# A change to a kernel

A Trainium2 kernel in Tile. Each change is traced through the code before it is run; then its result is given, and at the end why.

## The inputs

From the reference program:

~~~python
D_MODEL = 1024
BATCH = 1
SEQ = 256
DEPTH = 2
CHUNK = 64
Q_BLOCK = 128
LRU_WIDTH = 256
LRU_HEADS = 4
LRU_HEAD_DIM = LRU_WIDTH // LRU_HEADS
CONV_WIDTH = 4
LRU_C = 8.0
SG_WIDTH = 256
SG_GROUPS = 4
SG_GROUP_DIM = SG_WIDTH // SG_GROUPS
SG_LEN = 128
ATTN_HEADS = 4
ATTN_QK_DIM = 64
ATTN_V_DIM = 2 * ATTN_QK_DIM
ATTN_QK_TOTAL = ATTN_HEADS * 2 * ATTN_QK_DIM
ATTN_WIDTH = ATTN_HEADS * ATTN_V_DIM
N_BUCKETS = 32
MAX_DISTANCE = 2048
N_BRANCH = 3
FFN_HIDDEN = -(-8 * D_MODEL // (3 * 256)) * 256
EPS = 1e-6
_IN_SIZES = (LRU_WIDTH, LRU_WIDTH, SG_WIDTH, SG_WIDTH, ATTN_QK_TOTAL, ATTN_QK_TOTAL, ATTN_WIDTH, N_BRANCH * D_MODEL)
IN_COLS = sum(_IN_SIZES)
IN_SPLITS = tuple(int(s) for s in np.cumsum(_IN_SIZES)[:-1])
kernel_name = "hybrid_rglru_sgu_diffattn_trunk"
_first_inputs = setup_inputs
_narrow_inputs = setup_inputs
~~~

The reference program's inputs, by name, type and shape:

~~~text
x: float32 [1, 256, 1024]
ln1_g: float32 [2, 1024]
w_in: float32 [2, 1024, 5632]
b_gate: float32 [2, 3072]
conv_w: float32 [2, 4, 256]
conv_b: float32 [2, 256]
lru_wa: float32 [2, 4, 64, 64]
lru_ba: float32 [2, 256]
lru_wi: float32 [2, 4, 64, 64]
lru_bi: float32 [2, 256]
lru_lambda: float32 [2, 256]
sg_ln_g: float32 [2, 256]
sg_ln_b: float32 [2, 256]
sg_w: float32 [2, 4, 128, 128]
sg_b: float32 [2, 4, 128]
q_norm_g: float32 [2, 64]
k_norm_g: float32 [2, 64]
lambda_q1: float32 [2, 64]
lambda_k1: float32 [2, 64]
lambda_q2: float32 [2, 64]
lambda_k2: float32 [2, 64]
subln_g: float32 [2, 128]
rel_bias: float32 [32, 4]
w_pa: float32 [2, 256, 1024]
w_pb: float32 [2, 256, 1024]
w_pc: float32 [2, 512, 1024]
w_o: float32 [2, 1024, 1024]
ln2_g: float32 [2, 1024]
w_ff_gate: float32 [2, 1024, 2816]
w_ff_up: float32 [2, 1024, 2816]
w_ff_down: float32 [2, 2816, 1024]
~~~

## The kernel

This version passes the check below. Parts that the changes do not touch are left out, as marked.

~~~python
import math
from contextlib import ExitStack
import numpy as np
import concourse.bass as bass
import concourse.tile as tile
from concourse import mybir
from concourse._compat import with_exitstack
from concourse.masks import make_identity
F32 = mybir.dt.float32
F32R = mybir.dt.float32r
AF = mybir.ActivationFunctionType
ALU = mybir.AluOpType
AX = mybir.AxisListType
PSUM = bass.MemoryType.PSUM
P = 128
D = 1024
S = 256
NR = S // P
DEPTH = 2
LRU = 256
SGW = 256
NG = 4
H = 4
DK = 64
DV = 128
FFN = 2816
CONV = 4
EPS = 1e-6
NBUCK = 32
MAXDIST = 2048
MASKED = -1e30
NW = 512
C_XG, C_UV, C_Q, C_K, C_V, C_GATE = 0, 1, 2, 3, 4, 5
NREL = S + P
STAGES = 6
RING = 5
LAST = 4
R_CONV, R_CB, R_BA, R_BI, R_LAM, R_SGB, R_QG, R_KG, R_SUB, R_END = (
    0, 16, 20, 24, 28, 32, 40, 42, 44, 46)
def bucket(rel):
    half = NBUCK // 2
    exact = half // 2
    n = abs(rel)
    if n >= exact:
        big = exact
        step = MAXDIST // exact
        while big < half - 1 and n ** (half - exact) * 1 >= (exact ** (half - exact)) * step ** (big + 1 - exact):
            big += 1
        n = big
    return n + (half if rel > 0 else 0)
def bucket_onehot():
    out = np.zeros((NBUCK, NREL), np.float32)
    for j in range(NREL - 1):
        out[bucket(j - (S - 1)), j] = 1.0
    return out
class Flow:
    def __init__(self):
        self.tasks = []
    def add(self, gen, wait=0):
        task = [wait, gen]
        self.tasks.append(task)
        return task
    def _advance(self, task):
        try:
            task[0] = next(task[1]) or 1
        except StopIteration:
            self.tasks.remove(task)
    def tick(self):
        for task in list(self.tasks):
            task[0] -= 1
            if task[0] <= 0:
                self._advance(task)
    def start(self, gen):
        self._advance(self.add(gen))
    def finish(self, *tasks):
        for task in tasks:
            while any(t is task for t in self.tasks):
                self._advance(task)
@with_exitstack
def trunk(ctx: ExitStack, tc: tile.TileContext, a: dict, onehot: bass.AP, out: bass.AP):
    nc = tc.nc
    def pool(name, bufs, **kw):
        return ctx.enter_context(tc.tile_pool(name=name, bufs=bufs, **kw))
    const = pool("const", 1)
    lay = pool("lay", 1)
    ring = pool("ring", 1)
    act = pool("act", 8)
    work = pool("work", 1)
    small = pool("small", 2)
    psum = pool("psum", 1, space=PSUM)
    dram = pool("dram", 1, space=bass.MemoryType.DRAM)
    flow = Flow()
    turn = {"acc": 0, "tp": 0}
    def acc_bank():
        b = turn["acc"]
        turn["acc"] = (b + 1) % 4
        return psum.tile([P, NW], F32, tag=f"b{b}", name="acc")
    def tp_bank(b=None):
        if b is None:
            b = turn["tp"]
            turn["tp"] = (b + 1) % 4
        return psum.tile([P, NW], F32, tag=f"b{4 + b}", name="tp")
    def rows(w, k0, k, c0, c1):
        return w[k0 * P:(k0 + k) * P, c0:c1].rearrange("(k p) n -> p k n", p=P)
    nfull = FFN // NW
    rest = FFN - nfull * NW
    nk_down = FFN // P
    gates_order = [(0, 0), (1, 0), (2, 0), (0, 1), "merge0", (1, 1), (2, 1), "merge1"]
    def plan(l):
        def cols(w, c, n=4):
            return [[(0, NW, rows(w, 2 * u, 2, c * NW, (c + 1) * NW))] for u in range(n)]
        w_in, wd = a["w_in"][l], a["w_ff_down"][l]
        res = []
        for c in (C_XG, C_UV, C_Q, C_K, C_V):
            res += cols(w_in, c)
        for g in gates_order:
            if isinstance(g, tuple):
                res += cols(w_in, C_GATE + 2 * g[0] + g[1])
            else:
                n = int(g[-1])
                res += cols(a["w_pa"][l], n, 1) + cols(a["w_pb"][l], n, 1) + cols(a["w_pc"][l], n, 2)
        for n in range(2):
            res += cols(a["w_o"][l], n)
        for c in range(nfull + 1):
            if c < nfull:
                res += cols(a["w_ff_gate"][l], c) + cols(a["w_ff_up"][l], c)
            else:
                lo, hi = c * NW, FFN
                res += [[(0, rest, rows(a["w_ff_gate"][l], 2 * u, 2, lo, hi)),
                         (rest, 2 * rest, rows(a["w_ff_up"][l], 2 * u, 2, lo, hi))] for u in range(4)]
            if c:
                res += [[(0, D, wd[k * P:(k + 1) * P, :].unsqueeze(1))] for k in range(4 * c - 4, 4 * c)]
        res += [[(0, D, wd[k * P:(k + 1) * P, :].unsqueeze(1))] for k in range(4 * nfull, nk_down)]
        return res
    units = [u for l in range(DEPTH) for u in plan(l)]
    staged, made = [], []
    state = {"taken": 0, "atom": 0}
    freed = []
    def load():
        i = len(staged)
        parts = units[i]
        n = parts[-1][1]
        st = ring.tile([P, 1024 // n, n], F32, tag=f"st{i % STAGES}", name="st")
        for lo, hi, src in parts:
            if i == 0:
                for k in range(1024 // n):
                    nc.sync.dma_start(st[:, k:k + 1, lo:hi], src[:, k:k + 1, :])
            else:
                state["load"] = nc.sync.dma_start(st[:, :, lo:hi], src).ins
        staged.append(st)
    def make():
        for _ in making():
            pass
    def making():
        i = len(made)
        st = staged[i]
        staged[i] = None
        wh = ring.tile(list(st.shape), F32R, tag=f"wh{i % RING}", name="wh")
        wl = ring.tile(list(st.shape), F32R, tag=f"wl{i % RING}", name="wl")
        made.append((wh, wl))
        for k in range(st.shape[1]) if i == 0 else (slice(None),):
            state["wh"] = nc.scalar.activation(wh[:, k], st[:, k], AF.Copy).ins
            state["wl"] = nc.vector.tensor_tensor(wl[:, k], st[:, k], wh[:, k].bitcast(F32), ALU.subtract).ins
            yield
        if len(staged) < len(units):
            load()
    def pump(most):
        if state["atom"] in (3, 4):
            with tc.issue_after(state["start"]):
                make()
            return
        free = sum(1 for t in freed if t <= state["atom"] - 2)
        while most and len(made) < len(units) and len(made) - free < RING:
            make()
            most -= 1
    def take():
        i = state["taken"]
        while len(made) <= i:
            make()
        state["taken"] += 1
        w = made[i]
        made[i] = None
        return w
    def release():
        freed.append(state["atom"])
    def atom_done():
        state["atom"] += 1
        pump(1)
        flow.tick()
    def products(acc, lhs, k, w, kk, cols, first, last):
        (ah, al), (wh, wl) = lhs, w
        nc.tensor.matmul(acc, ah[:, k, :], wh[:, kk, cols], start=first, stop=False)
        nc.tensor.matmul(acc, ah[:, k, :], wl[:, kk, cols], start=False, stop=False)
        state["pe"] = nc.tensor.matmul(acc, al[:, k, :], wh[:, kk, cols], start=False, stop=last).ins
    def project(sets, nunits, acc):
        for u in range(nunits):
            w = take()
            for r in range(NR):
                for kk in range(2):
                    k = 2 * u + kk
                    products(acc[r], sets[r][k // 4], k % 4, w, kk, slice(0, NW),
                             k == 0, k == 2 * nunits - 1)
                if r == NR - 1:
                    release()
                atom_done()
    def accs():
        return [acc_bank() for _ in range(NR)]
    def act_pair():
        ah = act.tile([P, 4, P], F32R, tag="ah", name="ah")
        al = act.tile([P, 4, P], F32R, tag="al", name="al")
        return ah, al
    def transpose(tp, src, k, at=0):
        for j in range(k):
            nc.tensor.transpose(tp[:, (at + j) * P:(at + j + 1) * P], src[:, j * P:(j + 1) * P], ident)
    def split(ps, k, scale=None):
        ah, al = act_pair()
        h_, l_ = (t[:, :k, :].rearrange("p k n -> p (k n)") for t in (ah, al))
        if scale is None:
            nc.scalar.activation(h_, ps[:, :k * P], AF.Copy)
            nc.vector.tensor_tensor(l_, ps[:, :k * P], h_.bitcast(F32), ALU.subtract)
        else:
            nc.scalar.activation(h_, ps[:, :k * P], AF.Copy, scale=scale)
            nc.vector.scalar_tensor_tensor(l_, ps[:, :k * P], scale, h_.bitcast(F32), ALU.mult, ALU.subtract)
        return ah, al
    def split_by_tile(ps, scales):
        ah, al = act_pair()
        for j in range(4):
            last = nc.scalar.activation(ah[:, j, :], ps[:, j * P:(j + 1) * P], AF.Copy, scale=scales[:, j:j + 1])
        for j in range(4):
            nc.vector.scalar_tensor_tensor(al[:, j, :], ps[:, j * P:(j + 1) * P], scales[:, j:j + 1],
                                           ah[:, j, :].bitcast(F32), ALU.mult, ALU.subtract)
        return (ah, al), last.ins
    def rsqrt_mean(out_, sums, n, width):
        nc.gpsimd.tensor_scalar(out_, sums, 1.0 / n, EPS, ALU.mult, ALU.add)
        nc.gpsimd.tensor_tensor(out_, out_, mhalf[:, :width], ALU.pow)
    class Norm:
        def __init__(self, i):
            self.gain = gain0 if i == 0 else gains[:, 8 * i:8 * i + 8]
            self.sq = [small.tile([P, 2], F32, tag=f"nsq{r}", name="nsq") for r in range(NR)]
            self.rstd = [small.tile([P, 1], F32, tag=f"rstd{r}", name="rstd") for r in range(NR)]
            self.sets = [[None, None] for _ in range(NR)]
        def operand(self, r, n):
            tp = tp_bank()
            transpose(tp, xs[r][:, n * NW:(n + 1) * NW], 4)
            self.sets[r][n], self.last = split_by_tile(tp, self.gain[:, 4 * n:4 * n + 4])
        def square(self, r, n):
            junk = work.tile([P, NW], mybir.dt.bfloat16, tag="junk", name="junk")
            nc.scalar.activation(junk, xs[r][:, n * NW:(n + 1) * NW], AF.Square,
                                 accum_out=self.sq[r][:, n:n + 1])
            if n == 1:
                t = small.tile([P, 1], F32, tag=f"nss{r}", name="nss")
                nc.gpsimd.tensor_tensor(t, self.sq[r][:, 0:1], self.sq[r][:, 1:2], ALU.add)
                rsqrt_mean(self.rstd[r], t, D, 1)
        def halves(self, n):
            for r in range(NR):
                self.operand(r, n)
                yield 1
            for r in range(NR):
                self.square(r, n)
                yield 1
    xs = [const.tile([P, D], F32, name=f"x{r}") for r in range(NR)]
    ident = const.tile([P, P], F32, name="ident")
    mhalf = const.tile([P, 8], F32, name="mhalf")
    grows = const.tile([2 * DEPTH * 8, P], F32, name="grows")
    gains = const.tile([P, 2 * DEPTH * 8], F32, name="gains")
    grow0 = const.tile([8, P], F32, name="grow0")
    gain0 = const.tile([P, 8], F32, name="gain0")
    vrows = const.tile([R_END, P], F32, name="vrows")
    lqk = const.tile([P, 4, DEPTH * DK], F32, name="lqk")
    relb = const.tile([NBUCK, H], F32, name="relb")
    oneh = const.tile([NBUCK, NREL], F32, name="oneh")
    vecs = const.tile([P, R_END], F32, name="vecs")
    c4 = const.tile([P, 4], F32, name="c4")
    cqz = const.tile([P, DEPTH, 2], F32, name="cqz")
    subv = const.tile([P, DEPTH], F32, name="subv")
    neglam = const.tile([P, DEPTH], F32, name="neglam")
    btile = const.tile([P, H, S], F32, name="btile")
    def lam_init(l):
        return 0.8 - 0.6 * math.exp(-0.3 * l)
    def load_x(r, n):
        nc.sync.dma_start(xs[r][:, n * NW:(n + 1) * NW], a["x"][0, r * P:(r + 1) * P, n * NW:(n + 1) * NW])
    def load_rows(some):
        for row, key, pat, kw in some:
            src = a[key].rearrange(pat, **kw) if pat else a[key]
            for c in range(P // src.shape[1]):
                nc.sync.dma_start(vrows[row:row + src.shape[0], c * src.shape[1]:(c + 1) * src.shape[1]], src)
    vectors = [
        (R_CONV, "conv_w", "l w (t p) -> (l w t) p", dict(p=P)),
# ... lines 289 to 292 left out
        (R_SGB, "sg_b", "l g p -> (l g) p", {}),
        (R_SUB, "subln_g", None, {}),
        (R_QG, "q_norm_g", None, {}),
        (R_KG, "k_norm_g", None, {}),
    ]
    def load_tables():
        nc.gpsimd.dma_start(relb, a["rel_bias"])
        nc.gpsimd.dma_start(oneh, onehot)
        for i, key in enumerate(("lambda_q1", "lambda_k1", "lambda_q2", "lambda_k2")):
            src = a[key].rearrange("(o l) d -> o (l d)", o=1)
            nc.gpsimd.dma_start(lqk[:, i, :], src.to_broadcast([P, DEPTH * DK]))
    def constants():
        tp = tp_bank()
        nc.tensor.transpose(tp[:, :R_END], vrows, ident[:R_END, :R_END])
        nc.vector.tensor_copy(vecs, tp[:, :R_END])
        sp = const.tile([P, 6, 4], F32, name="sp")
        e, w, w2, pp, y = (sp[:, i, :] for i in range(5))
        lam = vecs[:, R_LAM:R_LAM + 4]
        nc.scalar.activation(e, lam, AF.Abs)
        nc.scalar.activation(e, e, AF.Exp, scale=-1.0)
        yield 1
        nc.vector.tensor_scalar(w, e, 2.0, None, ALU.add)
        nc.vector.reciprocal(w, w)
        nc.vector.tensor_tensor(w, w, e, ALU.mult)
        nc.vector.tensor_tensor(w2, w, w, ALU.mult)
        nc.vector.tensor_scalar(pp, w2, 1.0 / 19.0, None, ALU.mult)
        for k in range(8, 0, -1):
            nc.vector.scalar_tensor_tensor(pp, pp, 1.0 / (2 * k + 1), w2, ALU.add, ALU.mult)
# ... lines 321 to 325 left out
        for c in range(2):
            o = slice(c * DK, (c + 1) * DK)
            nc.vector.scalar_tensor_tensor(cqz[o, :, c], vecs[o, R_QG:R_QG + DEPTH], DK ** -0.5,
                                           vecs[o, R_KG:R_KG + DEPTH], ALU.mult, ALU.mult)
        for l in range(DEPTH):
            nc.vector.tensor_scalar(subv[:, l:l + 1], vecs[:, R_SUB + l:R_SUB + l + 1],
                                    1.0 - lam_init(l), None, ALU.mult)
        tp = tp_bank()
        nc.tensor.matmul(tp[:H, :NREL], relb, oneh, start=True, stop=True)
        brow = const.tile([H, NREL], F32, name="brow")
        nc.vector.tensor_copy(brow, tp[:H, :NREL])
        row = dram.tile([1, H * NREL], F32, name="brow_dram")
        scr = dram.tile([P, H, NREL], F32, name="bscr")
        with tc.issue_after(state["load"]):
            nc.sync.dma_start(row.rearrange("o (h n) -> (o h) n", h=H), brow)
        yield 4
        with tc.issue_after(state["load"]):
            nc.sync.dma_start(scr.rearrange("p h n -> p (h n)"), row.to_broadcast([P, H * NREL]))
        yield 4
        with tc.issue_after(state["load"]):
            for p0, n in ((0, S - 64), (64, S)):
                skew = bass.AP(scr.tensor, scr.offset + P - 1 + p0 * (H * NREL - 1),
                               [[H * NREL - 1, 64], [NREL, H], [1, n]])
                nc.sync.dma_start(btile[p0:p0 + 64, :, 0:n], skew)
        yield 4
        dots = const.tile([P, 2, DEPTH], F32, name="dots")
        for i in range(2):
            nc.vector.tensor_tensor(lqk[:, 2 * i, :], lqk[:, 2 * i, :], lqk[:, 2 * i + 1, :], ALU.mult)
            nc.vector.tensor_reduce(dots[:, i, :], lqk[:, 2 * i, :].rearrange("p (l d) -> p l d", l=DEPTH),
                                    AX.X, ALU.add)
        nc.scalar.activation(dots, dots, AF.Exp)
        yield 1
        for l in range(DEPTH):
            nc.vector.scalar_tensor_tensor(neglam[:, l:l + 1], dots[:, 1, l:l + 1], -lam_init(l),
                                           dots[:, 0, l:l + 1], ALU.add, ALU.subtract)
        yield 4
        ng = 2 * DEPTH * 8
        tp = tp_bank()
        nc.tensor.transpose(tp[:, :ng], grows, ident[:ng, :ng])
        nc.vector.tensor_copy(gains, tp[:, :ng])
    def layer_operands(l, dma):
        bd = lay.tile([P, 2, 2, P], F32, tag="bd", name="bd")
# ... lines 368 to 373 left out
        lngb = lay.tile([P, 2, SGW], F32, tag="lngb", name="lngb")
        for m, key in enumerate(("sg_ln_g", "sg_ln_b")):
            nc.sync.dma_start(lngb[:, m, :], a[key][l:l + 1, :].to_broadcast([P, SGW]))
        sgw = lay.tile([P, NG, P], F32, tag="sgw", name="sgw")
        dma.dma_start(sgw, a["sg_w"][l].rearrange("g t s -> t g s"))
        return bd, lngb, sgw
    def t2k(name):
        return work.tile([P, NW], F32, tag="t2k", bufs=8, name=name)
    def vec(row):
        return vecs[:, row:row + 1]
    def rglru(l, acc, rstd, bd, ysets):
        two = dict(t=2)
        xa_n = []
        for r in range(NR):
            t = work.tile([P, NW], F32, tag="nat", bufs=2, name="xan")
# ... lines 389 to 391 left out
        xaT = work.tile([P, 2, S + CONV - 1], F32, tag="xaT", name="xaT")
# ... lines 393 to 430 left out
        nc.scalar.activation(ga_, g_r, AF.Exp, scale=-1.0)
        nc.scalar.activation(gw, g_r, AF.Exp, scale=-2.0)
# ... lines 433 to 440 left out
        nc.scalar.activation(gq, gq, AF.Tanh, scale=math.sqrt(2.0 / math.pi))
        nc.scalar.activation(gw, gw, AF.Sqrt, scale=0.25)
# ... lines 443 to 457 left out
    def spatial(l, acc, rstd, lngb, sgw, ysets):
        u_n = work.tile([P, NR, SGW], F32, tag="u", name="u")
        v_n = work.tile([P, NR, SGW], F32, tag="vsg", name="vsg")
# ... lines 461 to 465 left out
        for r in range(NR):
            st = small.tile([P, 6], F32, tag="bnst", name="bnst")
            mv = small.tile([P, 2], F32, tag="bnmv", name="bnmv")
            rv = small.tile([P, 1], F32, tag="bnrv", name="bnrv")
# ... lines 470 to 475 left out
        tp = tp_bank()
        for g in range(NG):
            nc.tensor.transpose(tp[:, g * P:(g + 1) * P], sgw[:, g, :], ident)
        wsT = lay.tile([P, NG, P], F32, tag="wsT", name="wsT")
# ... lines 480 to 490 left out
        tp = tp_bank().rearrange("p (r g c) -> p r g c", r=NR, g=NG)
# ... lines 492 to 501 left out
        tp = tp_bank()
# ... lines 503 to 510 left out
    def normed(acc, rstd, res):
        rrs = []
        for r in range(NR):
            sq = work.tile([P, NW], F32, tag="sq", bufs=2, name="sq")
            nc.scalar.activation(sq, acc[r], AF.Square, scale=rstd[r])
            ss = small.tile([P, 8], F32, tag="ss8", name="ss8")
            nc.vector.tensor_reduce(ss, sq.rearrange("p (g d) -> p g d", d=DK), AX.X, ALU.add)
            rr = small.tile([P, 8], F32, tag="rr8", name="rr8")
# ... lines 519 to 523 left out
        for r in range(NR):
            t = work.tile([P, NW], F32, tag="nat", bufs=2, name="qkn")
# ... lines 526 to 531 left out
    def queries(l, acc, rstd, qz):
        q_n = []
        yield from normed(acc, rstd, q_n)
        for r in range(NR):
            tp = tp_bank()
            transpose(tp, q_n[r], 4)
            qz[r] = work.tile([P, 2, H, P], F32, tag="qz", bufs=2, name="qz")
            for c in range(2):
                nc.scalar.activation(qz[r][:, c], tp.rearrange("p (h s) -> p h s", h=H), AF.Copy,
                                     scale=cqz[:, l, c:c + 1])
            yield 1
    def keys(acc, rstd, kT):
        k_n = []
        yield from normed(acc, rstd, k_n)
        for r in range(NR):
            tp = tp_bank()
            transpose(tp, k_n[r], 4)
            nc.vector.tensor_copy(kT[:, :, r * P:(r + 1) * P], tp.rearrange("p (h s) -> p h s", h=H))
            yield 1
    def attention(l, qz, kT, vv, ysets):
# ... lines 552 to 554 left out
        def scores(i):
# ... lines 556 to 558 left out
            st = work.tile([P, 2, S], F32, tag="s", bufs=3, name="s")
            nm = small.tile([P, 2], F32, tag="nm", bufs=3, name="nm")
            ss = small.tile([P, 2], F32, tag="ssum", bufs=3, name="ssum")
# ... lines 562 to 569 left out
        def differ(i):
            r, h = heads[i]
            nk = (r + 1) * P
            st, ss = live[i]
            if h == 0:
                rec[r] = small.tile([P, H, 2], F32, tag="rec", name="rec")
            nc.vector.reciprocal(rec[r][:, h, :], ss)
            nr = small.tile([P, 1], F32, tag="nratio", name="nratio")
            nc.vector.scalar_tensor_tensor(nr, rec[r][:, h, 1:2], neglam[:, l:l + 1], ss[:, 0:1],
                                           ALU.mult, ALU.mult)
            nc.vector.scalar_tensor_tensor(st[:, 0, :nk], st[:, 1, :nk], nr, st[:, 0, :nk], ALU.mult, ALU.add)
        def turned(i):
            r, h = heads[i]
            st, _ = live[i]
            ta = tp_bank(3)
            transpose(ta, st[:, 0, :], r + 1)
            at = work.tile([P, 2, P], F32, tag="at", bufs=2, name="at")
            nc.scalar.activation(at[:, :r + 1, :], ta[:, :(r + 1) * P].rearrange("p (j s) -> p j s", s=P), AF.Copy)
            live[i] = at
        def values(i):
            r, h = heads[i]
            if h == 0:
                o_ps[r] = tp_bank(0)
            at = live.pop(i)
            for j in range(r + 1):
                nc.tensor.matmul(o_ps[r][:, h * DV:(h + 1) * DV], at[:, j, :], vv[j][:, h * DV:(h + 1) * DV],
                                 start=(j == 0), stop=(j == r))
        def finish(r):
            o = work.tile([P, H, DV], F32, tag="o", bufs=2, name="o")
            nc.vector.tensor_tensor(o, o_ps[r].rearrange("p (h e) -> p h e", h=H),
                                    rec[r][:, :, 0:1].to_broadcast([P, H, DV]), ALU.mult)
            sq = work.tile([P, NW], F32, tag="sq", bufs=2, name="sqo")
            nc.scalar.activation(sq, o.rearrange("p h e -> p (h e)"), AF.Square)
            yield 1
            ss = small.tile([P, H], F32, tag="sso", name="sso")
            nc.vector.tensor_reduce(ss, sq.rearrange("p (h e) -> p h e", h=H), AX.X, ALU.add)
            ro = small.tile([P, H], F32, tag="ro", name="ro")
            rsqrt_mean(ro, ss, DV, H)
            yield 2
            nc.vector.tensor_tensor(o, o, ro.unsqueeze(2).to_broadcast([P, H, DV]), ALU.mult)
            yield 1
            tp = tp_bank(3)
            transpose(tp, o.rearrange("p h e -> p (h e)"), 4)
            ysets[r][1] = split(tp, 4, subv[:, l:l + 1])
        n = len(heads)
        for i in range(n + 4):
            if i >= 4 and heads[i - 4][1] == H - 1:
                flow.start(finish(heads[i - 4][0]))
            if 0 <= i - 3 < n:
                values(i - 3)
# ... lines 620 to 626 left out
    def layer(l, norm1, operands):
        rstd = norm1.rstd
        bd, lngb, sgw = operands
        ysets = [[act_pair(), None] for _ in range(NR)]
        qz, vv = [None] * NR, []
        kT = work.tile([P, H, S], F32, tag="kT", name="kT")
        def win_chunk():
            acc = accs()
            project(norm1.sets, 4, acc)
            return acc
        def copy_v(acc):
            for r in range(NR):
                t = work.tile([P, NW], F32, tag="vv", bufs=2, name="vv")
                nc.scalar.activation(t, acc[r], AF.Copy, scale=rstd[r])
                vv.append(t)
            yield 1
        acc = win_chunk()
        ta = flow.add(rglru(l, acc, rstd, bd, ysets))
        if l == 0:
            flow.add(constants())
        acc = win_chunk()
        tb = flow.add(spatial(l, acc, rstd, lngb, sgw, ysets))
        acc = win_chunk()
        tq = flow.add(queries(l, acc, rstd, qz))
        acc = win_chunk()
        tk = flow.add(keys(acc, rstd, kT))
        acc = win_chunk()
        tv = flow.add(copy_v(acc))
        flow.tick()
        flow.finish(tv)
        flow.finish(ta, tb, tq, tk)
        flow.add(attention(l, qz, kT, vv, ysets))
        tg = {}
        merged = [None, None]
        def gate(b, n, bg, acc):
            for r in range(NR):
                t = t2k("tg")
                nc.vector.scalar_tensor_tensor(t, acc[r], rstd[r], bg, ALU.mult, ALU.add)
                nc.scalar.activation(t, t, AF.Tanh, scale=0.5)
                tg[b, n, r] = t
            yield 1
        def weigh(b, n, acc):
            for r in range(NR):
                g = tg.pop((b, n, r))
                m = merged[r][:, n * NW:(n + 1) * NW]
                nc.vector.scalar_tensor_tensor(g if b else m, g, 1.0, acc[r], ALU.add, ALU.mult)
                if b:
                    eng = nc.vector if n and b == 2 else nc.gpsimd
                    eng.tensor_tensor(m, m, g, ALU.add)
            yield 1
        msets = [[None, None] for _ in range(NR)]
        def merged_operand(n):
            for r in range(NR):
                tp = tp_bank()
                transpose(tp, merged[r][:, n * NW:(n + 1) * NW], 4)
                msets[r][n] = split(tp, 4)
                yield 1
        def merge(n):
            for b in range(3):
# ... lines 686 to 688 left out
                for u in range(nu):
                    w = take()
                    for r in range(NR):
                        for kk in range(2):
                            products(acc[r], ysets[r][b // 2], k0 + 2 * u + kk, w, kk, slice(0, NW),
                                     u == 0 and kk == 0, u == nu - 1 and kk == 1)
                        if r == NR - 1:
                            release()
                        atom_done()
                flow.add(weigh(b, n, acc))
                if n == 1 and b == 0:
                    flow.add(merged_operand(0), 1)
        bgs = {}
        def bias_load(g):
            bg = work.tile([P, NW], F32, tag="bg", bufs=2, name="bg")
            c0 = g[0] * D + g[1] * NW
            nc.gpsimd.dma_start(bg, a["b_gate"][l:l + 1, c0:c0 + NW].to_broadcast([P, NW]))
            bgs[g] = bg
        order = [g for g in gates_order if isinstance(g, tuple)]
        for r in range(NR):
            merged[r] = work.tile([P, D], F32, tag="merged", bufs=2, name="merged")
        bias_load(order[0])
        for g in gates_order:
            if isinstance(g, tuple):
                i = order.index(g)
                if i + 1 < len(order):
                    bias_load(order[i + 1])
                flow.add(gate(*g, bgs.pop(g), win_chunk()))
            else:
                flow.finish(*list(flow.tasks))
                merge(int(g[-1]))
        norm2 = Norm(2 * l + 1)
        def residual(n, acc):
            for r in range(NR):
                xh = xs[r][:, n * NW:(n + 1) * NW]
                nc.vector.scalar_tensor_tensor(xh, acc[r], 0.5, xh, ALU.mult, ALU.add)
            yield 1
            yield from norm2.halves(n)
        flow.tick()
        flow.add(merged_operand(1), 1)
        for n in range(2):
            acc = accs()
            project(msets, 4, acc)
            flow.add(residual(n, acc))
        nxt = Norm(2 * (l + 1)) if l + 1 < DEPTH else None
        rstd2 = norm2.rstd
        hsets = {}
        def hidden(c, sg, us, w, banks):
            for r in range(NR):
                nc.vector.scalar_tensor_tensor(sg[r][:, :w], us[r], rstd2[r], sg[r][:, :w], ALU.mult, ALU.mult)
            yield 1
            for r in range(NR):
                tp = tp_bank(banks[r])
                transpose(tp, sg[r], w // P)
                hsets[c, r] = split(tp, w // P)
                yield 1
        def silu(gs, w, sg):
            for r in range(NR):
                t = t2k("sg")
                nc.scalar.activation(t[:, :w], gs[r], AF.Silu, scale=rstd2[r])
                sg.append(t)
            yield 1
        def gate_up(c):
            sg = []
            if c < nfull:
                ga = accs() if c == 0 else [tp_bank(0), tp_bank(1)]
                project(norm2.sets, 4, ga)
                ts = flow.add(silu(ga, NW, sg))
                ua = accs() if c == 0 else [tp_bank(2), tp_bank(3)]
                project(norm2.sets, 4, ua)
                flow.finish(ts)
                return flow.add(hidden(c, sg, ua, NW, (0, 1) if c else (2, 3)))
            ga = [tp_bank(0), tp_bank(1)]
            project(norm2.sets, 4, ga)
            flow.finish(flow.add(silu([t[:, :rest] for t in ga], rest, sg)))
            return flow.add(hidden(c, sg, [t[:, rest:] for t in ga], rest, (2, 3)))
        downs = {}
        def down(k, w, r, n):
            products(downs[r, n], hsets[k // 4, r], k % 4, w, 0, slice(n * NW, (n + 1) * NW),
                     k == 0, k == nk_down - 1)
        def down_units(ks):
            if not downs:
                for n in range(2):
                    for r in range(NR):
                        downs[r, n] = acc_bank()
            for k in ks:
                w = take()
                for n in range(2):
                    for r in range(NR):
                        down(k, w, r, n)
                    if n == 1:
                        release()
                    atom_done()
        def last_units(ks):
            ws = [take() for k in ks]
            for n in range(2):
                if nxt is None:
                    for r in range(NR):
                        for k, w in zip(ks, ws):
                            down(k, w, r, n)
                        atom_done()
                        xh = xs[r][:, n * NW:(n + 1) * NW]
                        nc.vector.tensor_tensor(xh, xh, downs[r, n], ALU.add)
                        nc.sync.dma_start(out[0, r * P:(r + 1) * P, n * NW:(n + 1) * NW], xh)
                else:
                    for k, w in zip(ks, ws):
                        for r in range(NR):
                            down(k, w, r, n)
                        if n == 1:
                            release()
                        atom_done()
                    flow.add(added(n))
        def added(n):
            for r in range(NR):
                xh = xs[r][:, n * NW:(n + 1) * NW]
                nc.vector.tensor_tensor(xh, xh, downs[r, n], ALU.add)
            yield 1
            yield from nxt.halves(n)
        for c in range(nfull + 1):
            th = gate_up(c)
            if 1 <= c < nfull:
                down_units(range(4 * c - 4, 4 * c))
                flow.finish(th)
        ks = list(range(4 * nfull - 4, nk_down))
        down_units(ks[:-LAST])
        flow.finish(th)
        if nxt is not None:
            ops = layer_operands(l + 1, nc.sync)
        last_units(ks[-LAST:])
        if nxt is None:
            return None
        return nxt, ops
    def gain_rows(i):
        return a["ln2_g" if i % 2 else "ln1_g"][i // 2].rearrange("(k p) -> k p", p=P)
    def first_halves():
        for r in range(NR):
            with tc.issue_after(state["pe"]):
                norm.operand(r, 1)
            state["start"] = norm.last
            yield 1
        with tc.issue_after(norm.last):
            for n in range(2):
                for r in range(NR):
                    norm.square(r, n)
        yield 1
    with tc.manual_schedule():
        load_x(0, 0)
        nc.sync.dma_start(grow0, gain_rows(0))
        load()
        load_x(1, 0)
        load()
        load_x(0, 1)
        load_x(1, 1)
        load()
        load()
        nc.gpsimd.memset(mhalf, -0.5)
        make_identity(nc, ident)
        nc.scalar.activation(mhalf[:, 0:1], mhalf[:, 0:1], AF.Copy)
        nc.gpsimd.memset(btile[0:64, :, S - 64:S], MASKED)
        tp = tp_bank()
        nc.tensor.transpose(tp[:, :8], grow0, ident[:8, :8])
        nc.vector.tensor_copy(gain0, tp[:, :8])
        load_rows(vectors[:6])
        norm = Norm(0)
        first = making()
        next(first)
        norm.operand(0, 0)
        list(first)
        norm.operand(1, 0)
        load_rows(vectors[6:])
        make()
    operands = layer_operands(0, nc.gpsimd)
    load_tables()
    for i in range(2 * DEPTH):
        nc.gpsimd.dma_start(grows[8 * i:8 * i + 8, :], gain_rows(i))
    flow.add(first_halves(), 1)
    res = norm, operands
    for l in range(DEPTH):
        res = layer(l, *res)
_INS = ["x", "ln1_g", "w_in", "b_gate", "conv_w", "conv_b", "lru_wa", "lru_ba", "lru_wi", "lru_bi",
        "lru_lambda", "sg_ln_g", "sg_ln_b", "sg_w", "sg_b", "q_norm_g", "k_norm_g", "lambda_q1",
        "lambda_k1", "lambda_q2", "lambda_k2", "subln_g", "rel_bias", "w_pa", "w_pb", "w_pc", "w_o",
        "ln2_g", "w_ff_gate", "w_ff_up", "w_ff_down"]
def kernel(**inputs):
    import concourse.bacc as bacc
    from concourse.bass_utils import run_bass_kernel_spmd
    nc = bacc.Bacc("TRN2", target_bir_lowering=False, num_devices=1)
    arrays, aps = {}, {}
    def given(name, arr):
        arrays[f"in_{name}_dram"] = arr
        return nc.dram_tensor(f"in_{name}_dram", arr.shape, mybir.dt.from_np(arr.dtype),
                              kind="ExternalInput").ap()
# ... lines 881 to 883 left out
    out = nc.dram_tensor("out_0_dram", (1, S, D), F32, kind="ExternalOutput").ap()
    with tile.TileContext(nc) as tc:
        trunk(tc, aps, onehot, out)
    r = run_bass_kernel_spmd(nc, [arrays], core_ids=[0])
    return r.results[0]["out_0_dram"]
~~~

## The check

Each version is built for the chip and then run in the instruction-level simulator with its race detector on. The run must end, and the outputs must be finite and agree with the reference within bounds. A version can fail by a data race, a semaphore race, a deadlock, NaN or inf, wrong values, a read of memory that it has not written, or a refusal by the build. The simulator fills memory that was never written with NaN and refuses most reads of bytes that still belong to an earlier tile. Tile gives a tile its slot at its first write; tiles of one tag take their slots in the order in which the code first writes them, while other ready work may be reordered; a deadlock over slots is found when the kernel is built.

## Change 1, to the kernel above

~~~diff
--- before.py
+++ after.py
@@ -33,7 +33,9 @@
 C_XG, C_UV, C_Q, C_K, C_V, C_GATE = 0, 1, 2, 3, 4, 5
 NREL = S + P
 STAGES = 6
+AHEAD = 5
 RING = 5
+SEVEN = (1, 3)
 LAST = 4
 R_CONV, R_CB, R_BA, R_BI, R_LAM, R_SGB, R_QG, R_KG, R_SUB, R_END = (
     0, 16, 20, 24, 28, 32, 40, 42, 44, 46)
@@ -85,6 +87,7 @@
     lay = pool("lay", 1)
     ring = pool("ring", 1)
     act = pool("act", 8)
+    sums = pool("sums", 3)
     work = pool("work", 1)
     small = pool("small", 2)
     psum = pool("psum", 1, space=PSUM)
@@ -106,55 +109,113 @@
     rest = FFN - nfull * NW
     nk_down = FFN // P
     gates_order = [(0, 0), (1, 0), (2, 0), (0, 1), "merge0", (1, 1), (2, 1), "merge1"]
+    loads, cuts = [], []
+    def unit(parts, slot=None):
+        loads.append((slot, parts))
+        return len(loads) - 1
     def plan(l):
+        def cut(parts):
+            cuts.append((unit(parts), []))
         def cols(w, c, n=4):
-            return [[(0, NW, rows(w, 2 * u, 2, c * NW, (c + 1) * NW))] for u in range(n)]
+            for u in range(n):
+                cut([(0, NW, rows(w, 2 * u, 2, c * NW, (c + 1) * NW))])
+        def down_cut(k):
+            cut([(0, D, wd[k * P:(k + 1) * P, :].unsqueeze(1))])
+        def seven(c):
+            def half(w, kh):
+                return [rows(w, 4 * kh + 2 * u, 2, c * NW, (c + 1) * NW) for u in range(2)]
+            b11, b21 = (half(a["w_ff_gate"][l], kh) for kh in range(2))
+            b12, b22 = (half(a["w_ff_up"][l], kh) for kh in range(2))
+            ks = iter(range(4 * c - 4, 4 * c))
+            x = [unit([(0, NW, b11[u])], "merged") for u in range(2)]
+            y = [unit([(0, NW, b12[u])], "qz") for u in range(2)]
+            cuts.extend((x[u], [(x[u], b12[u]), (y[u], b22[u])]) for u in range(2))
+            for u in range(2):
+                cut([(0, NW, b21[u])])
+            down_cut(next(ks))
+            cuts.extend((x[u], [(x[u], b22[u])]) for u in range(2))
+            down_cut(next(ks))
+            down_cut(next(ks))
+            cuts.extend((x[u], [(x[u], b21[u])]) for u in range(2))
+            for u in range(2):
+                cut([(0, NW, b22[u])])
+            cuts.extend((y[u], []) for u in range(2))
+            down_cut(next(ks))
+            cuts.extend((x[u], []) for u in range(2))
         w_in, wd = a["w_in"][l], a["w_ff_down"][l]
-        res = []
         for c in (C_XG, C_UV, C_Q, C_K, C_V):
-            res += cols(w_in, c)
+            cols(w_in, c)
         for g in gates_order:
             if isinstance(g, tuple):
-                res += cols(w_in, C_GATE + 2 * g[0] + g[1])
+                cols(w_in, C_GATE + 2 * g[0] + g[1])
             else:
                 n = int(g[-1])
-                res += cols(a["w_pa"][l], n, 1) + cols(a["w_pb"][l], n, 1) + cols(a["w_pc"][l], n, 2)
+                cols(a["w_pa"][l], n, 1)
+                cols(a["w_pb"][l], n, 1)
+                cols(a["w_pc"][l], n, 2)
         for n in range(2):
-            res += cols(a["w_o"][l], n)
+            cols(a["w_o"][l], n)
         for c in range(nfull + 1):
+            if c in SEVEN:
+                seven(c)
+                continue
             if c < nfull:
-                res += cols(a["w_ff_gate"][l], c) + cols(a["w_ff_up"][l], c)
+                cols(a["w_ff_gate"][l], c)
+                cols(a["w_ff_up"][l], c)
             else:
                 lo, hi = c * NW, FFN
-                res += [[(0, rest, rows(a["w_ff_gate"][l], 2 * u, 2, lo, hi)),
-                         (rest, 2 * rest, rows(a["w_ff_up"][l], 2 * u, 2, lo, hi))] for u in range(4)]
+                for u in range(4):
+                    cut([(0, rest, rows(a["w_ff_gate"][l], 2 * u, 2, lo, hi)),
+                         (rest, 2 * rest, rows(a["w_ff_up"][l], 2 * u, 2, lo, hi))])
             if c:
-                res += [[(0, D, wd[k * P:(k + 1) * P, :].unsqueeze(1))] for k in range(4 * c - 4, 4 * c)]
-        res += [[(0, D, wd[k * P:(k + 1) * P, :].unsqueeze(1))] for k in range(4 * nfull, nk_down)]
-        return res
-    units = [u for l in range(DEPTH) for u in plan(l)]
-    staged, made = [], []
-    state = {"taken": 0, "atom": 0}
+                for k in range(4 * c - 4, 4 * c):
+                    down_cut(k)
+        for k in range(4 * nfull, nk_down):
+            down_cut(k)
+    for l in range(DEPTH):
+        plan(l)
+    last_cut = {i: n for n, (i, _) in enumerate(cuts)}
+    staged, made = {}, []
+    state = {"taken": 0, "atom": 0, "loads": 0, "ring": 0, "out": 0}
     freed = []
     def load():
-        i = len(staged)
-        parts = units[i]
-        n = parts[-1][1]
-        st = ring.tile([P, 1024 // n, n], F32, tag=f"st{i % STAGES}", name="st")
-        for lo, hi, src in parts:
-            if i == 0:
-                for k in range(1024 // n):
-                    nc.sync.dma_start(st[:, k:k + 1, lo:hi], src[:, k:k + 1, :])
+        while state["loads"] < len(loads):
+            i = state["loads"]
+            slot, parts = loads[i]
+            n = parts[-1][1]
+            if slot is None:
+                if state["out"] == AHEAD:
+                    return
+                tag = f"st{state['ring'] % STAGES}"
+                state["ring"] += 1
+                state["out"] += 1
             else:
-                state["load"] = nc.sync.dma_start(st[:, :, lo:hi], src).ins
-        staged.append(st)
+                tag = slot
+                if sum(loads[j][0] == slot for j in staged) == 2:
+                    return
+            state["loads"] += 1
+            if slot is None:
+                st = ring.tile([P, 1024 // n, n], F32, tag=tag, name="st")
+            else:
+                st = work.tile([P, 1024 // n, n], F32, tag=tag, bufs=2, name="st")
+            for lo, hi, src in parts:
+                if i == 0:
+                    for k in range(1024 // n):
+                        nc.sync.dma_start(st[:, k:k + 1, lo:hi], src[:, k:k + 1, :])
+                else:
+                    state["load"] = nc.sync.dma_start(st[:, :, lo:hi], src).ins
+            staged[i] = st
+            if slot is None:
+                return
     def make():
         for _ in making():
             pass
     def making():
         i = len(made)
-        st = staged[i]
-        staged[i] = None
+        j, adds = cuts[i]
+        while j not in staged:
+            load()
+        st = staged[j]
         wh = ring.tile(list(st.shape), F32R, tag=f"wh{i % RING}", name="wh")
         wl = ring.tile(list(st.shape), F32R, tag=f"wl{i % RING}", name="wl")
         made.append((wh, wl))
@@ -162,15 +223,19 @@
             state["wh"] = nc.scalar.activation(wh[:, k], st[:, k], AF.Copy).ins
             state["wl"] = nc.vector.tensor_tensor(wl[:, k], st[:, k], wh[:, k].bitcast(F32), ALU.subtract).ins
             yield
-        if len(staged) < len(units):
-            load()
+        for m, src in adds:
+            nc.gpsimd.dma_start(staged[m], src, accum_op=ALU.add)
+        if last_cut[j] == i:
+            del staged[j]
+            state["out"] -= loads[j][0] is None
+        load()
     def pump(most):
         if state["atom"] in (3, 4):
             with tc.issue_after(state["start"]):
                 make()
             return
         free = sum(1 for t in freed if t <= state["atom"] - 2)
-        while most and len(made) < len(units) and len(made) - free < RING:
+        while most and len(made) < len(cuts) and len(made) - free < RING:
             make()
             most -= 1
     def take():
@@ -187,11 +252,11 @@
         state["atom"] += 1
         pump(1)
         flow.tick()
-    def products(acc, lhs, k, w, kk, cols, first, last):
+    def products(acc, lhs, k, w, kk, cols, first, last, **kw):
         (ah, al), (wh, wl) = lhs, w
-        nc.tensor.matmul(acc, ah[:, k, :], wh[:, kk, cols], start=first, stop=False)
-        nc.tensor.matmul(acc, ah[:, k, :], wl[:, kk, cols], start=False, stop=False)
-        state["pe"] = nc.tensor.matmul(acc, al[:, k, :], wh[:, kk, cols], start=False, stop=last).ins
+        nc.tensor.matmul(acc, ah[:, k, :], wh[:, kk, cols], start=first, stop=False, **kw)
+        nc.tensor.matmul(acc, ah[:, k, :], wl[:, kk, cols], start=False, stop=False, **kw)
+        state["pe"] = nc.tensor.matmul(acc, al[:, k, :], wh[:, kk, cols], start=False, stop=last, **kw).ins
     def project(sets, nunits, acc):
         for u in range(nunits):
             w = take()
@@ -748,6 +813,78 @@
                 nc.scalar.activation(t[:, :w], gs[r], AF.Silu, scale=rstd2[r])
                 sg.append(t)
             yield 1
+        s_ops = {}
+        def block_sums():
+            t = {}
+            for r in range(NR):
+                for n in range(2):
+                    ah, al = norm2.sets[r][n]
+                    t[r, n] = t2k("sum").rearrange("p (k n) -> p k n", n=P)
+                    nc.gpsimd.tensor_tensor(t[r, n], ah.bitcast(F32), al.bitcast(F32), ALU.add)
+                    yield 1
+            for name, o, p, q, op in (("s1", (1, 1), (1, 0), (1, 1), ALU.subtract),
+                                      ("s3", (1, 0), (0, 0), (1, 0), ALU.subtract),
+                                      ("s2", (0, 0), (1, 1), (0, 0), ALU.subtract),
+                                      ("s4", (0, 1), (0, 1), (0, 0), ALU.add)):
+                nc.gpsimd.tensor_tensor(t[o], t[p], t[q], op)
+                yield 1
+                if name == "s1":
+                    sh, sl = (work.tile([P, 4, P], F32R, tag="vv", bufs=2, name=n) for n in ("sh", "sl"))
+                else:
+                    sh, sl = (sums.tile([P, 4, P], F32R, tag=n, name=n) for n in ("sh", "sl"))
+                nc.scalar.activation(sh, t[o], AF.Copy)
+                nc.vector.tensor_tensor(sl, t[o], sh.bitcast(F32), ALU.subtract)
+                s_ops[name] = sh, sl
+                yield 1
+        def block(bank, lhs, first):
+            for u in range(2):
+                w = take()
+                for kk in range(2):
+                    k = 2 * u + kk
+                    products(bank, lhs, k, w, kk, slice(0, NW), first and k == 0, k == 3, skip_group_check=True)
+                release()
+                atom_done()
+        def half_hidden(c, r, t, sg):
+            nc.vector.scalar_tensor_tensor(sg, t, rstd2[r], sg, ALU.mult, ALU.mult)
+            yield 1
+            tp = tp_bank(3)
+            transpose(tp, sg, 4)
+            hsets[c, r] = split(tp, 4)
+            yield 1
+        def seven(c):
+            (a11, a12), (_, a22) = norm2.sets
+            ks = iter(range(4 * c - 4, 4 * c))
+            x, w, z = tp_bank(2), tp_bank(0), tp_bank(1)
+            def copy(bank):
+                t = t2k("part")
+                nc.scalar.activation(t, bank, AF.Copy)
+                return t
+            def gate0(t):
+                nc.vector.tensor_tensor(t, t, w, ALU.add)
+                nc.scalar.activation(t, t, AF.Silu, scale=rstd2[0])
+                yield 1
+            block(x, a11, True)
+            g0 = copy(x)
+            block(w, a12, True)
+            flow.start(gate0(g0))
+            down_units([next(ks)])
+            block(z, s_ops["s1"], True)
+            u1 = copy(z)
+            down_units([next(ks)])
+            down_units([next(ks)])
+            block(x, s_ops["s2"], False)
+            u0 = copy(x)
+            block(z, s_ops["s4"], False)
+            nc.vector.tensor_tensor(u0, z, u0, ALU.subtract)
+            t0 = flow.add(half_hidden(c, 0, u0, g0), 1)
+            block(x, s_ops["s3"], False)
+            nc.vector.tensor_tensor(u1, u1, x, ALU.subtract)
+            down_units([next(ks)])
+            flow.finish(t0)
+            block(x, a22, False)
+            g1 = t2k("sg")
+            nc.scalar.activation(g1, x, AF.Silu, scale=rstd2[1])
+            return flow.add(half_hidden(c, 1, u1, g1), 1)
         def gate_up(c):
             sg = []
             if c < nfull:
@@ -804,8 +941,18 @@
                 nc.vector.tensor_tensor(xh, xh, downs[r, n], ALU.add)
             yield 1
             yield from nxt.halves(n)
+        flow.add(block_sums(), 2)
+        th = None
         for c in range(nfull + 1):
-            th = gate_up(c)
+            if c in SEVEN:
+                th = seven(c)
+                continue
+            if th is not None and c - 1 in SEVEN:
+                before = th
+                th = gate_up(c)
+                flow.finish(before)
+            else:
+                th = gate_up(c)
             if 1 <= c < nfull:
                 down_units(range(4 * c - 4, 4 * c))
                 flow.finish(th)
~~~

### Trace

1. The diff, in order.
 - Constants: `AHEAD = 5`, `SEVEN = (1, 3)`.
 - New pool `sums` with 3 buffers, tags `sh` and `sl`.
 - `plan` now fills `loads` and `cuts`. `seven(c)` in it stages x in tag `merged` and y in tag `qz`.
 - `load` and `making` keep `staged` as a dict, with the counts `ring` and `out`; `making` also issues accumulating DMAs from gpsimd.
 - `pump` counts `len(cuts)`.
 - `products` passes extra keywords through.
 - `block_sums`, `block`, `half_hidden` and `seven` are new. They use PSUM tags b4 to b7 through `tp_bank`, and SBUF tags `t2k`, `vv`, `sh`, `sl`, `ah` and `al`.
 - The chunk loop calls `seven(c)` for c = 1 and 3.

2. Algebra, with A rows r and K halves n, and B11/B21 the gate halves, B12/B22 the up halves. `block_sums` gives s1 = A21−A22, s3 = A11−A21, s2 = A21−A22−A11, s4 = A12+s2.
 - The staged x goes B11, then B11+B12, then plus B22, then plus B21. The staged y is B12+B22.
 - u0 = z − x = s1(B11+B12) + s4·B22 − A11·B11 − s2(B11+B12+B22), which reduces to A11·B12 + A12·B22.
 - After s3, bank x holds A21·B11 − A22(B11+B12+B22). So u1 = A21·B12 + A22·B22, and adding A22 times the full sum gives A21·B11 + A22·B21.
 All four blocks are right, so wrong values do not come from signs.

3. Cut order against take order. `plan` gives x,x; b21,b21; down; x,x; down; down; x,x; b22,b22; y,y; down; x,x. `seven` takes a11; a12; down; s1; down, down; s2; s4; s3; down; a22. The two lists match, 18 cuts each.

4. Are the accumulating DMAs legal and ordered? `nc.gpsimd.dma_start(staged[m], src, accum_op=ALU.add)` is issued from GpSimd; the Trainium skill's page on DMA ties per-element accumulate to SWDGE, that is GpSimd. It also warns that an accumulate beside another access of the same bytes can lose data, and asks for a wait on the earlier DMA's semaphore. Here every access goes through one tracked tile: y is loaded, then added to, then cut. Tile's tracking orders those accesses. Closed.

5. Is y[u] in `staged` at its add? Loads run x0, x1, y0, y1 in one pass of the `while`, because only a ring unit ends it. For c = 3 the guard `== 2` could stop at x. The c = 1 x units are deleted at their last cuts, before the c = 2 cuts are made, so the next `load()` takes them. Closed.

6. Tags `merged` and `qz`. x and y are [P, 2, 512] F32, 4 KiB per partition, as are `merged` [P, D] and `qz` [P, 2, H, P]. x follows the 8 c = 0 units, and staging plus made weights lead by about 10. So x may be asked for late in the w_o phase. The last `merged` transposes come from `flow.add(merged_operand(1), 1)` in the first few ticks of w_o's 16 atoms. `qz` is read in attention, finished before `merge(0)` by `flow.finish(*list(flow.tasks))`. Closed.

7. PSUM banks in `seven(1)`: `x, w, z = tp_bank(2), tp_bank(0), tp_bank(1)`, that is tags b6, b4 and b5, one buffer each. x is first written in `block(x, a11, True)` and last read by the final `nc.scalar.activation(g1, x, AF.Silu, ...)`. So b6 stays with x for the whole of `seven`.

8. Is anyone else using b6 in that span? At c = 0 the loop runs `th = gate_up(0)` and nothing finishes it: `if 1 <= c < nfull` is false. `gate_up(0)` ends in `flow.add(hidden(c, sg, ua, NW, (0, 1) if c else (2, 3)))`, so `hidden(0)` will use `tp_bank(2)` then `tp_bank(3)`. It is added after the last atom of `project(norm2.sets, 4, ua)`, and no tick comes between that and `seven(1)`.

9. Ticks by hand.
 - `block(x)`, u = 0: the matmuls write x, so x has b6. `atom_done` gives tick 1: `hidden` runs its two `scalar_tensor_tensor` lines and yields 1.
 - u = 1: more matmuls into x. Tick 2: `hidden` calls `tp_bank(2)` for r = 0 and transposes into it.
 That tile is the next of tag b6 after x, and tiles of one tag are first written in code order. It must therefore wait for x's release.
 - Tick 3, in `block(w)`: r = 1 takes `tp_bank(3)`, tag b7, which is not held by x.

10. Can x be released without `hsets[0, 0]`? That operand comes from `split(tp, ...)` of the blocked tile. `down_units([next(ks)])`, k = 0, reads it for r = 0. x's remaining work is s2, s3 and a22, none of which reads `hsets[0, 0]` directly, so a scheduler able to reorder might still get through. The weight ring decides. The down cut is number 4 of the group. Its wh/wl slot is tag `i % RING`, one buffer, and is wanted again by number 9, the second cut of s2 (cuts 5,6 are s1, 7,8 are downs, 9,10 are s2).

11. Correcting the numbering in step 10: s2's two cuts are 9 and 10, so number 9 is the first of the two. The conclusion stands. Cut 9 cannot be written until down 0's matmuls have read cut 4. Down 0 waits for `hsets[0, 0]`, that for the transposes into b6, that for x's release, and x's release for the s2 matmuls that read cut 9. The circle is closed whatever reordering is allowed. At the second seven, c = 3, `flow.finish(th)` after c = 2 has already emptied `hidden(2)`, so only c = 1 is caught.

12. Other places.
 - `act` pool: 4 norm pairs, 2 of c−1 and at most 2 of c make 8, the buffer count.
 - `half_hidden` uses b7, which neither x, w nor z holds.
 - s1 goes to `vv`, whose attention readers are finished by then.
 - z accumulates across s1 and s4 with `first` set only for s1, and the same holds for x after a11. PSUM bits survive the copies between, since the Trainium skill's PSUM page says Vector and Scalar accesses leave `has_written` alone.
 - Space: `sums` adds 12 KiB; the full total cannot be formed because lines are left out.

13. Weighing. The values and the staging hold. The certain fault is the b6 circle at c = 1 of layer 0: x holds the bank, the pending transposes of `hidden(0)` need it, and the ring keeps x from finishing without them. It is met when slots are assigned, before any value exists. The forecast is a deadlock found at build; a space refusal stays a small possibility.

Verdict before the run: it deadlocks (chance of passing: 4 in 100).

### Result

The version deadlocked.

~~~text
DeadlockException: Deadlock detected!
Tile st_2574 (needed by I-2575, InstDMACopy from kernel.py::206) is waiting for a slot of tag 'qz' of pool 'work' (bufs=2); all of that tag's slots are held by st_1999, st_2001.
Tile bg_4274 (needed by I-4275, InstDMACopy from kernel.py::770) is waiting for a slot of tag 'bg' (without tag= or offset=, a tile's tag is its name) of pool 'work' (bufs=2); all of that tag's slots are held by bg_4133, bg_4135.
Tile st_2570 (needed by I-2571, InstDMACopy from kernel.py::206) is waiting for a slot of tag 'merged' of pool 'work' (bufs=2); all of that tag's slots are held by st_1995, st_1997.
Tile st_2404 (needed by I-2405, InstDMACopy from kernel.py::206) is waiting for a slot of tag 'st2' of pool 'ring' (bufs=1); all of that tag's slots are held by st_2209.
Tile st_2438 (needed by I-2439, InstDMACopy from kernel.py::206) is waiting for a slot of tag 'st3' of pool 'ring' (bufs=1); all of that tag's slots are held by st_2230.
Tile tp_2245 (needed by I-2246, InstMatmult from kernel.py::279) is waiting for a slot of tag 'b6' of pool 'psum' (bufs=1); all of that tag's slots are held by tp_2217.
Tile st_2460 (needed by I-2461, InstDMACopy from kernel.py::206) is waiting for a slot of tag 'st4' of pool 'ring' (bufs=1); all of that tag's slots are held by st_2286.
Tile wh_2360 (needed by I-2362, InstActivation from kernel.py::223) is waiting for a slot of tag 'wh0' of pool 'ring' (bufs=1); all of that tag's slots are held by wh_2282.
Tile wh_2378 (needed by I-2380, InstActivation from kernel.py::223) is waiting for a slot of tag 'wh1' of pool 'ring' (bufs=1); all of that tag's slots are held by wh_2300.
Tile wh_2318 (needed by I-2320, InstActivation from kernel.py::223) is waiting for a slot of tag 'wh2' of pool 'ring' (bufs=1); all of that tag's slots are held by wh_2226.
Tile st_2478 (needed by I-2479, InstDMACopy from kernel.py::206) is waiting for a slot of tag 'st5' of pool 'ring' (bufs=1); all of that tag's slots are held by st_2304.
[cut]
~~~

## Trying a fix

Steps 8 to 11 of the trace found it: tp_2245 is `hidden(0)`'s first transpose, waiting for b6, held by x, tp_2217. The first down weight is cut 68 + 4 = 72, so tag wh2, matching wh_2226; wh_2318, cut 77, waits for it. The listing is cut.

~~~diff
--- before.py
+++ after.py
@@ -895,5 +895,5 @@
                 project(norm2.sets, 4, ua)
                 flow.finish(ts)
-                return flow.add(hidden(c, sg, ua, NW, (0, 1) if c else (2, 3)))
+                return flow.add(hidden(c, sg, ua, NW, (0, 1) if c else (3, 3)))
             ga = [tp_bank(0), tp_bank(1)]
             project(norm2.sets, 4, ga)
~~~

`hidden(0)` now transposes both row tiles through b7 on ticks 2 and 3, before the first down at atom 5; x, w and z hold b6, b4 and b5, and each split frees b7. `half_hidden` takes b7 only later. The act pool peaks at 8 pairs and the weight cuts then drain in order. The remaining risk is a hidden second fault: space, the accumulating DMAs, or PSUM groups reopened after a read. Chance of passing: 82 in 100.

The patched version passed the check.

The pass confirms that moving `hidden(0)` to b7 ends the circle and that no second fault shows in the check; the patched version was not run on a chip. It cures the fault and keeps the whole change. It gives up a bank: the second row's transposes now wait for the first row's split to free b7. Finishing `hidden(0)` before `seven(1)` is another place to mend, at the cost of their overlap; it was not run.

## Why change 1 failed

The rule that decides the case is that a tag with one slot hands it over only at release, in first-write order. The order comes from the check's text, and the wait for a held slot shows in the message. Before the change, no feed-forward tile in b6 took matmuls both before and after a down product: `ua` in b6 had all its matmuls first, so no down stood between its first matmul and the last one that its release waited for.

On a chip. The build stops while the instructions are being ordered, so no program exists and nothing reaches a chip.

The trace in hindsight. The forecast of a deadlock at build was right. Steps 7 to 11 decided it, with the ring distance of five from cut 4 to cut 9 of the group. One false phrase stands in step 10, "the second cut of s2" for number 9; it is the first, as step 11 already corrects. The 18 cuts, 12 KiB and 16 atoms hold on a recount. The patched version's pass settles, for the check, the question of space, which step 12 could not total because lines are left out.

To carry over. When a change makes a PSUM tile long-lived under a fixed single-buffer tag, list the generator tasks still pending at that point and the tags they will request. Then check whether the tile's own release needs anything, such as a weight-ring slot, that waits on one of those tasks.
